# A change to a kernel

A Trainium2 kernel in raw Bass. Each change is traced through the code before it is run; then its result is given, and at the end why.

## The inputs

From the reference program:

~~~python
D_MODEL = 1024
BATCH = 1
SEQ = 512
DEPTH = 1
GRID_W = 64
CTX_LEN = 256
SSD_HEADS = 8
SSD_HEAD_DIM = 64
SSD_INNER = SSD_HEADS * SSD_HEAD_DIM
SSD_STATE = 64
SSD_GROUPS = 2
SSD_CONV = 5
SSD_XBC = SSD_INNER + 2 * SSD_GROUPS * SSD_STATE
SSD_COLS = SSD_INNER + SSD_XBC + 2 * SSD_HEADS
HG_HEADS = 4
HG_DK = 128
HG_DV = 128
HG_INNER = HG_HEADS * HG_DV
HG_COLS = 5 * HG_INNER
D_MIX = SSD_INNER + HG_INNER
IN_COLS = SSD_COLS + HG_COLS
CHUNK = 64
N_EXPERTS = 32
TOP_K = 4
D_FF = D_MODEL
SWIGLU_ALPHA = 1.702
SWIGLU_LIMIT = 7.0
MOE_BLOCK = 128
EPS = 1e-6
kernel_name = 'hybrid_ssd_hgrn2_moe_diffusion_block'
_drawn_inputs = setup_inputs
def setup_inputs(seed: int = 0) -> dict:
    key = jax.random.key(seed)
    ks = jax.random.split(key, 26)
    f32 = jnp.float32
    nrm = lambda k, shape, s: jax.random.normal(k, shape, f32) * s
    dt0 = jnp.exp(jax.random.uniform(ks[10], (DEPTH, 2, SSD_HEADS), f32, math.log(1e-3), math.log(1e-1)))
    return {
        'x': nrm(ks[0], (BATCH, SEQ, D_MODEL), 1.0),
        'c': nrm(ks[1], (BATCH, D_MODEL), 1.0),
        'ctx': nrm(ks[2], (BATCH, CTX_LEN, D_MODEL), 1.0),
        'c_ctx': nrm(ks[3], (D_MODEL,), 1.0),
        'ada_w': nrm(ks[4], (DEPTH, D_MODEL, 6 * D_MODEL), 0.5 * D_MODEL ** -0.5),
        'ada_b': nrm(ks[5], (DEPTH, 6 * D_MODEL), 0.02),
        'mix_pre_norm': 1.0 + nrm(ks[6], (DEPTH, D_MODEL), 0.02),
        'mix_post_norm': 1.0 + nrm(ks[7], (DEPTH, D_MODEL), 0.02),
        'w_in': nrm(ks[8], (DEPTH, D_MODEL, IN_COLS), D_MODEL ** -0.5),
        'w_out': nrm(ks[9], (DEPTH, D_MIX, D_MODEL), D_MIX ** -0.5),
        'ssd_conv_w': nrm(ks[11], (DEPTH, SSD_CONV, SSD_XBC), SSD_CONV ** -0.5),
        'ssd_conv_b': nrm(ks[12], (DEPTH, SSD_XBC), 0.02),
        'ssd_dt_bias': dt0 + jnp.log(-jnp.expm1(-dt0)),
        'ssd_a_log': jnp.log(jax.random.uniform(ks[13], (DEPTH, 2, SSD_HEADS), f32, 1.0, 16.0)),
        'ssd_d': 1.0 + nrm(ks[14], (DEPTH, SSD_HEADS), 0.1),
        'ssd_norm': 1.0 + nrm(ks[15], (DEPTH, SSD_INNER), 0.02),
        'hg_lb': 1.0 + nrm(ks[16], (DEPTH + 1, 2, HG_INNER), 0.1),
        'hg_norm': 1.0 + nrm(ks[17], (DEPTH, HG_INNER), 0.02),
        'ffn_pre_norm': 1.0 + nrm(ks[18], (DEPTH, D_MODEL), 0.02),
        'ffn_post_norm': 1.0 + nrm(ks[19], (DEPTH, D_MODEL), 0.02),
        'router_w': nrm(ks[20], (DEPTH, D_MODEL, N_EXPERTS), D_MODEL ** -0.5),
        'router_b': nrm(ks[21], (DEPTH, N_EXPERTS), 0.01),
        'moe_w1': nrm(ks[22], (DEPTH, N_EXPERTS, D_MODEL, 2 * D_FF), D_MODEL ** -0.5),
        'moe_b1': nrm(ks[23], (DEPTH, N_EXPERTS, 2 * D_FF), 0.02),
        'moe_w2': nrm(ks[24], (DEPTH, N_EXPERTS, D_FF, D_MODEL), D_FF ** -0.5),
        'moe_b2': nrm(ks[25], (DEPTH, N_EXPERTS, D_MODEL), 0.02),
    }
def setup_inputs(seed=0):
    import zlib
    import numpy as np
    out = dict(_drawn_inputs(seed))
    spreads = {}
    factors = {'ctx': 5.511,
     'c_ctx': 6.275,
     'mix_pre_norm': 2.938,
     'mix_post_norm': 3.113,
     'ssd_conv_b': 3.393,
     'ssd_norm': 4.904,
     'hg_lb': 8.0,
     'hg_norm': 5.884,
     'ffn_post_norm': 25.707,
     'router_b': 4.283,
     'moe_b1': 8.0,
     'moe_b2': 8.0,
     'ssd_d': 2.751}
    for name, (base, spread) in spreads.items():
        noise = np.random.default_rng([zlib.crc32(name.encode()), seed]).standard_normal(out[name].shape)
        drawn = base * np.exp(spread * noise) if base else spread * noise
        out[name] = __import__('jax').numpy.asarray(drawn.astype(out[name].dtype))
    for name, factor in factors.items():
        out[name] = (out[name] * factor).astype(out[name].dtype)
    return out
~~~

## The kernel

This version passes the check below. Parts that the changes do not touch are left out, as marked.

~~~python
from contextlib import ExitStack
import numpy as np
import concourse.bass as bass
from concourse import mybir
F32 = mybir.dt.float32
BF16 = mybir.dt.bfloat16
U32 = mybir.dt.uint32
ALU = mybir.AluOpType
ACT = mybir.ActivationFunctionType
AX = mybir.AxisListType.X
P = 128
D = 1024
KD = D // P
SEQ, CTX = 512, 256
GRID_W = 64
ROWS = SEQ // GRID_W
NL, NCX = SEQ // P, CTX // P
# ... lines 18 to 22 left out
HH, HD = 4, 128
HIN = HH * HD
NE, TOPK, DFF = 32, 4, 1024
ALPHA, LIMIT = 1.702, 7.0
EPS = 1e-6
# ... lines 28 to 37 left out
COL = dict(z=(0, SIN), xs=(SIN, SIN), bcd=(2 * SIN, XBC - SIN + 2 * SH),
           q=(SSD_COLS, HIN), ff=(SSD_COLS + HIN, HIN), fb=(SSD_COLS + 2 * HIN, HIN),
           v=(SSD_COLS + 3 * HIN, HIN), g=(SSD_COLS + 4 * HIN, HIN))
# ... lines 41 to 47 stand in the diff
HEAD = [("q", h) for h in range(HH)] + [("ff", 0), ("fb", 0)]
FILL = {(c, L): u for c, us in enumerate((
# ... lines 50 to 59 stand in the diff
TAIL = [("ada", j) for j in range(4, 12)]
# ... lines 61 to 71 stand in the diff
    CC[_n] = slice(_o, _o + _w)
    _o += _w
NCC = _o
RR, _o = {}, 0
for _n, _w in (("lbraw", 2048), ("snorm", 512), ("hnorm", 512), ("dtb", 16), ("alog", 16), ("dsk", 8), ("rb", 32),
# ... lines 77 to 91 left out
    m.append(np.eye(P, dtype=bool))
# ... lines 93 to 124 left out
def program(nc, x, ctx_in, cols, rows, w_ada, w_in, w_out, w_rt, w1, w2, bb, cf_in, cu_in, rc_in, out):
    with ExitStack() as es:
        sems = {}
        def sem(n):
            if n not in sems:
                sems[n] = es.enter_context(nc.semaphore(n))
            return sems[n]
        def sb(n, shape, dt=F32):
            return es.enter_context(nc.sbuf_tensor(n, shape, dt))
        cf = sb("cf", [P, NCF])
        cu = sb("cu", [P, 7, P], U32)
        ident, le, ge, gt, lt, ones, iota = [cf[:, i * P:(i + 1) * P] for i in range(7)]
        colv = sb("colv", [P, NCC])
        rowv = sb("rowv", [P, NSM])
        row = {n: rowv[:, RR[n] - RR["snorm"]:RR[n] - RR["snorm"] + w] for n, w in
               (("snorm", 512), ("hnorm", 512), ("dtb", 16), ("alog", 16), ("dsk", 8), ("rb", 32))}
        sc = sb("sc", [P, KD, 32])
        mcol = sb("mcol", [P, 16, 2])
        mf = sb("mf", [P, 16])
        arow = sb("arow", [P, 512])
# ... lines 145 to 150 stand in the diff
        eal = sb("eal", [P, 16])
        ARENA = 48152
        arena = sb("arena", [P, ARENA])
# ... lines 154 to 167 left out
        W = {r: at(o, 4096, "p (k n) -> p k n", k=KD) for r, o in (("A", W0), ("B", W0 + 4096), ("C", S0))}
# ... lines 169 to 173 left out
        qT = at(QV0, 2048, "p (h t) -> p h t", h=HH)
# ... lines 175 to 189 left out
        osb = la[:, 0]
        zz = at(LA0 + 2048, 2048, "p (c n) -> p c n", c=NL)
        gg = at(K0, 2048, "p (c n) -> p c n", c=NL)
# ... lines 193 to 198 left out
        ys = at(T0 + 3584, 1024, "p (b n) -> p b n", b=2)
        yt = at(T0 + 5120, 512)
        junk2 = at(T0 + 4608, 1024)
        mixT = at(QV0, 4096, "p (k t) -> p k t", k=KD)
# ... lines 203 to 258 left out
        cnt_u = sb("cnt_u", [1, 2], U32)
        eid = sb("eid", [1, NCOL], U32)
        ixH, ixL = [sb(n, [P, 2], U32) for n in ("ixH", "ixL")]
        spH, spL = [sb(n, [P, 1], U32) for n in ("spH", "spL")]
        ones3 = sb("ones3", [35, P], BF16)
        pall = es.enter_context(nc.psum_tensor("pall", [P, 8, 512], F32))
        ps = [pall[:, b, :] for b in range(8)]
# ... lines 266 to 271 left out
        def perm(ap, c=None):
            v = ap.rearrange("p (r g) -> p g r", g=GRID_W)
            n = GRID_W // NL
            return v if c is None else v[:, c * n:(c + 1) * n, :]
        def heads(ap, w=64):
            return ap.unsqueeze(2).to_broadcast([ap.shape[0], ap.shape[1], w])
        def chained(eng):
            n = {}
            def done(ins, s):
                ins.then_inc(sem(s), 1)
                n[s] = n.get(s, 0) + 1
# ... lines 283 to 289 stand in the diff
            return kk[:, d, c - 1 + 2 * d]
        block = es.enter_context(nc.Block())
        @block.sync
        def _(sp):
            nc.sync.dma_start(cf[:], cf_in).then_inc(sem("consts_in"), 16)
            nc.sync.dma_start(colv[:], cols).then_inc(sem("consts_in"), 16)
            def load_x(b):
                src = ctx_in if b == 0 else x[(b - 1) * 2 * P:b * 2 * P, :]
                nc.sync.dma_start(xt[:, 2 * b:2 * b + 2, :], src.rearrange("(b p) n -> p b n", p=P)).then_inc(sem(f"x_in{b}"), 16)
            def load(i):
                name, j = LOADS[i]
                for p in BEFORE[name, j] if i >= 4 else ():
                    sp.wait_ge(sem("unit_done"), LAST[p] + 1)
                if name == "ada":
                    b, l = j // 4, j % 4
                    src = w_ada[256 * l:256 * l + 256, 2048 * b:2048 * b + 2048]
                    to = adaw[:, l] if b == 0 else Wk[ROOM[name, j]]
                elif name == "out":
                    src = w_out[:, j * 512:(j + 1) * 512]
                    to = W[ROOM[name, j]]
                else:
                    src = w_in[:, COL[name][0]:COL[name][0] + COL[name][1]]
                    to = W[ROOM[name, j]][:, :, 0:src.shape[1]]
                nc.sync.dma_start(to, src.rearrange("(k p) n -> p k n", p=P)).then_inc(sem(f"ada_in{i}" if i < 4 else f"w_in{ROOM[name, j]}"), 16)
                if LOADS[i - 2] in (("ada", 7), ("ada", 11)):
                    b = LOADS[i - 2][1] // 4 - 1
                    sp.wait_ge(sem("unit_read"), NU[LOADS[i - 2]] + 1)
                    for g in range(4):
                        nc.sync.dma_start(ada_d[4 * b + g:4 * b + g + 1, :], arow[32 * g:32 * g + 1, :]).then_inc(sem("ada_out"), 16)
# ... lines 319 to 337 left out
            sp.wait_ge(sem("mix_read"), 2 * NL)
            sp.wait_ge(sem("ada_out"), 16 * len(TAIL))
# ... lines 340 to 349 left out
            def load_slot(s, e):
                if s < 16:
                    h, k = s % 8 // 4, s % 4
                    src = w1[e, k * 256:(k + 1) * 256, h * 1024:(h + 1) * 1024]
                else:
                    src = w2[e, (s - 16) * 256:(s - 15) * 256, :]
                nc.sync.dma_start(wr[s], src.rearrange("a (k p) n -> p (a k) n", p=P)).then_inc(sem(f"slot_in{s}"), 16)
# ... lines 357 to 361 left out
            sp.wait_ge(sem("unit_done"), NU["z", NL - 1] + 1)
# ... lines 363 to 369 left out
            for c in range(NL):
# ... lines 371 to 374 left out
                if c == 1:
                    sp.wait_ge(sem("unit_done"), len(UNITS))
# ... lines 377 to 423 left out
        def _(pe):
            mm = nc.tensor.matmul
            tp = nc.tensor.transpose
            def unit(u):
                name, j = u
                i = AT[group(u)]
                if i < 4:
# ... lines 431 to 441 stand in the diff
                            last = mm(b[32 * g:32 * g + 32, :], sc[:, 2 * l + k, :], w[:, k, g * 512:(g + 1) * 512],
                                      start=2 * l + k == 0, stop=2 * l + k == KD - 1)
                    last.then_inc(sem("unit_done"), 1)
# ... lines 445 to 451 stand in the diff
                            lhs = hT[:, k, t * P:(t + 1) * P] if t < NCX else hN[:, k, (t - NCX) * P:(t - NCX + 1) * P]
# ... lines 453 to 456 left out
                for k in range(KD):
                    if u == ("q", 0):
                        pe.wait_ge(sem("h_mod"), k + 1)
                    if name in ("ff", "fb", "v", "g"):
# ... lines 461 to 467 left out
                    elif name in ("xl", "bl", "cl"):
                        a = dict(x=j * P, b=0, c=P)[name[0]]
                        o, lhs, rhs = b, w[:, k, a:a + P], hN[:, k, :]
                    elif name in ("xc", "bc"):
                        a = dict(x=j * P, b=0)[name[0]]
                        o, lhs, rhs = b[:, 0:CTX], w[:, k, a:a + P], hT[:, k, 0:CTX]
                    else:
                        o, lhs, rhs = b, mixT[:, k, j * P:(j + 1) * P], w[:, k, :]
                    last = mm(o, lhs, rhs, start=k == 0, stop=k == KD - 1)
                last.then_inc(sem("unit_done"), 1)
            def ada_turn():
                pe.wait_ge(sem("unit_read"), 4)
# ... lines 480 to 503 left out
            def sums(c):
# ... lines 505 to 507 left out
                for d in range(2):
                    for h in range(HH):
                        sl = slice(h * HD, (h + 1) * HD)
# ... lines 511 to 513 left out
            for c in range(NL):
# ... lines 515 to 521 left out
                for L in range(8):
# ... lines 523 to 537 left out
                    if L == 3:
                        pe.wait_ge(sem("unit_read"), NU["v", c] + 1)
                        pe.wait_ge(sem("hkw"), HSUM[c + 1])
                        for d in HDIRS[c]:
                            for h in range(HH):
                                sl = slice(h * HD, (h + 1) * HD)
# ... lines 544 to 550 left out
                for h in range(HH):
                    sl = slice(h * HD, (h + 1) * HD)
# ... lines 553 to 556 left out
            back = list(BACK1)
            n = HSUM[NL]
            for d in range(2):
                for t in range(NCX):
# ... lines 561 to 567 left out
                    unit(back.pop(0))
                pe.wait_ge(sem("hkw"), n)
                for h in range(HH):
                    sl = slice(h * HD, (h + 1) * HD)
                    for t in range(NCX):
                        last = mm(ps[4 + d][:, sl], kc[:, d, t, sl], vv[:, NL + t, sl], start=t == 0, stop=t == NCX - 1)
                last.then_inc(sem("hctx_done"), 1)
            unit(back.pop(0))
            pe.wait_ge(sem("o_sum"), 1)
            pe.wait_ge(sem("ho_read"), NL)
            for c in range(NL):
                if c >= 2:
                    pe.wait_ge(sem("o_sum"), c)
                for h in range(HH):
                    sl = slice(h * HD, (h + 1) * HD)
# ... lines 583 to 589 stand in the diff
            LG = dts[:, 1]
            for d in range(2):
                sl = slice(8 * d, 8 * d + 8)
                mm(ps[7][:, 48 * d:48 * d + 48].rearrange("p (t n) -> p t n", n=8), (gt, lt)[d], LG[:, :, sl], start=True, stop=False)
                mm(ps[7][:, 48 * d + 8 * d:48 * d + 8 * d + 8], ones, LG[:, 1 - d, sl], start=False, stop=True)
                mm(ps[7][:, 256 + 32 * d:288 + 32 * d].rearrange("p (c n) -> p c n", n=8), (le, ge)[d], LG[:, NCX:, sl],
# ... lines 596 to 599 left out
            for t in range(NT):
                o = CX0 + t * P if t < NCX else (t - NCX) * P
                if t >= 2:
                    pe.wait_ge(sem("xs_read"), t - 1)
                for m in range(5):
# ... lines 605 to 611 stand in the diff
                if t == 0:
                    continue
# ... lines 614 to 616 left out
                for g in range(SG):
                    o = ps[6 + d][64 * g:64 * g + 64, 0:256]
                    sl, sv = slice(64 * g, 64 * g + 64), slice(256 * g, 256 * g + 256)
                    if t == 1:
                        mm(o, Bt[:, 0, sl], vw[:, (n - 1) % 2, sv], start=True, stop=False)
                        last = mm(o, Bt[:, 1, sl], vw[:, n % 2, sv], start=False, stop=True)
                    else:
                        last = mm(o, Bt[:, t, sl], vw[:, n % 2, sv], start=True, stop=True)
                last.then_inc(sem("su_done"), 1)
# ... lines 626 to 633 stand in the diff
                d, hf = q4 // 2, q4 % 2
                m = 4 * c + q4
                if m >= 2:
                    pe.wait_ge(sem("se_read"), m - 1)
                for h in range(4):
                    a = 8 * d + 4 * hf + h
# ... lines 640 to 655 stand in the diff
                decays(c, 1)
                if c:
                    pe.wait_ge(sem("sy_read"), c)
                for g in range(SG):
                    gs = slice(64 * g, 64 * g + 64)
                    last = mm(ps[3 + 3 * g][:, 0:P], BT[gs, sl], CT[gs, sl], start=True, stop=True)
# ... lines 662 to 669 left out
                for g in range(SG):
                    gs = slice(64 * g, 64 * g + 64)
# ... lines 672 to 679 stand in the diff
            for _ in range(4):
                unit(outs.pop(0))
            pe.wait_ge(sem("post_in"), 112)
            for c in range(NL):
                for _ in range(min(2, len(outs))):
                    unit(outs.pop(0))
                pe.wait_ge(sem("xn_ready"), c + 1)
                for h in range(2):
# ... lines 688 to 690 left out
                    for m in range(4):
                        last = tp(ps[5 + n % 2][:, m * P:(m + 1) * P], x1n[:, c, (4 * h + m) * P:(4 * h + m + 1) * P], ident)
# ... lines 693 to 849 left out
        def _(act):
            A = nc.scalar.activation
            done = chained(act)
            act.wait_ge(sem("consts_in"), 32)
            act.wait_ge(sem("mod_ready"), 1)
            A(sc[:, :, 0:2], colv[:, CC["c"]].rearrange("p (k s) -> p k s", s=2), ACT.Silu).then_inc(sem("sc_ready"), 1)
# ... lines 856 to 862 stand in the diff
                            act.wait_ge(sem("unit_read"), NU[u])
                        act.sem_inc(sem("unit_read"), 1)
                        return
                    if j > 3:
# ... lines 867 to 873 stand in the diff
                elif name == "q":
                    i = A(qT[:, j, :], b, ACT.Silu)
                elif name == "v":
                    i = A(vv[:, j, :], b, ACT.Copy)
                elif name in ("xl", "bl", "cl", "xc", "bc"):
                    m = dict(x=j, b=4, c=5)[name[0]]
                    if CONVS.index(m) >= 2:
                        act.wait_ge(sem("conv_done"), CONVS.index(m) - 1)
                    else:
                        act.wait_ge(sem("raw_zeroed"), 1)
                    i = A(raw[:, m % 2, 2:2 + SEQ], b, ACT.Copy) if name[1] == "l" else \
                        A(raw[:, m % 2, 6 + SEQ:6 + SEQ + CTX], b[:, 0:CTX], ACT.Copy)
                elif name == "dt":
                    i = A(dts[:, 0].rearrange("p t n -> p (t n)"), b[:, 0:NT * 16], ACT.Copy)
                elif name == "g":
                    i = A(gg[:, j, :], b, ACT.Silu)
                elif name == "z":
                    i = A(zz[:, j, :], b, ACT.Silu)
                else:
                    i = A(mt[:, j, (name == "out1") * 512:(name == "out1") * 512 + 512], b, ACT.Copy)
                i.then_inc(sem("unit_read"), 1)
            def square_x(t):
# ... lines 896 to 898 left out
                A(ss[:, 2, t:t + 1], ss[:, 1, t:t + 1], ACT.Sqrt).then_inc(sem("r_rt"), 1)
            def order_x(t):
                for h in range(2):
# ... lines 902 to 904 left out
                    src = ps[5 + n % 2].rearrange("p (k r g) -> p k r g", k=4, r=2)
# ... lines 906 to 924 left out
            for u in HEAD:
                read(u)
# ... lines 927 to 929 left out
            def sums(c):
                if c:
                    act.wait_ge(sem("e_sub"), 7 * c)
                for d in range(2):
                    act.wait_ge(sem("g_done"), 2 * c + d + 1)
                    A(Gs[:, d].rearrange("p h t -> p (h t)"), ps[3 + d], ACT.Copy).then_inc(sem("g_copied"), 1)
            def level(c, L):
                act.wait_ge(sem("e_sub"), 7 * c + L + 1)
                e = EE[:, (8 * c + L) % 2].rearrange("p w h t -> p (w h t)")
# ... lines 939 to 943 left out
            for c in range(NL):
# ... lines 945 to 947 left out
                    A(eG[:, d].rearrange("p h t -> p (h t)"), ps[3 + d], ACT.Exp).then_inc(sem("g_read"), 1)
                for L in range(8):
                    if L + 1 < 7:
                        level(c, L + 1)
                    for f in range(5):
                        if (c, f) in FILL and FREAD[f] == L:
                            read(FILL[c, f])
                    if L == 2:
                        act.wait_ge(sem("heq"), 2 * (c + 1))
# ... lines 957 to 959 left out
                    if L == 3 and c + 1 < NL:
                        log_decay(c + 1)
                    if L == 4:
                        for d in HDIRS[c]:
                            act.wait_ge(sem("hu_done"), HSUM[c] + HDIRS[c].index(d) + 1)
                            A(kk[:, d, c, :], ps[3 + d], ACT.Copy).then_inc(sem("hu_read"), 1)
# ... lines 966 to 969 left out
                A(vv[:, c, :], ps[7], ACT.Copy).then_inc(sem("ho_read"), 1)
            act.wait_ge(sem("f_ready"), 2 * NT)
            A(lac, lac, ACT.Ln).then_inc(sem("la_ready"), 1)
            back = list(BACK1)
            n = HSUM[NL]
            for m in range(2 * NCX):
# ... lines 976 to 980 left out
                read(back.pop(0))
# ... lines 982 to 985 left out
            A(eal[:], row["alog"], ACT.Exp).then_inc(sem("dt_log"), 1)
            def smooth(j):
# ... lines 988 to 998 stand in the diff
            for d in range(2):
                A(t3[:, :, 8 * d:8 * d + 8], ps[7][:, 48 * d:48 * d + 48].rearrange("p (t n) -> p t n", n=8), ACT.Exp)
                src = ps[7][:, 256 + 32 * d:288 + 32 * d].rearrange("p (c n) -> p c n", n=8)
# ... lines 1002 to 1008 stand in the diff
                    for q4 in range(4):
# ... lines 1010 to 1013 left out
                if c:
                    act.wait_ge(sem("y_gated"), c)
# ... lines 1016 to 1029 stand in the diff
            for c in range(NL):
                for j, (s, src) in enumerate((("m", mt), ("n", x1))):
                    if s == "m":
                        act.wait_ge(sem("unit_read"), NU["out1", c] + 1)
                    if s == "n":
                        act.wait_ge(sem("x1_ready"), c + 1)
                    done(A(junk2, src[:, c, :], ACT.Square, accum_out=ss[:, 0, c:c + 1]), "r_sq")
                    act.wait_ge(sem("r_ms"), NT + 2 * c + j + 1)
                    A(ss[:, 2, c:c + 1], ss[:, 1, c:c + 1], ACT.Sqrt).then_inc(sem("r_rt"), 1)
                    if s == "m" and outs:
                        read(outs.pop(0))
                        read(outs.pop(0))
            act.wait_ge(sem("route_step"), 2)
            A(xrank, ps[1][0:NE, :], ACT.Copy).then_inc(sem("route_kept"), 1)
            act.wait_ge(sem("route_step"), 4)
            A(kmt, ps[4][0:NE, :], ACT.Copy).then_inc(sem("route_kept"), 1)
# ... lines 1046 to 1066 left out
            def keep_heavy(hf, n):
                act.wait_ge(sem("act_turned"), n + 1)
                A(aT[:, 4 * hf:4 * hf + 4, :].rearrange("p k t -> p (k t)"), ps[6 + hf], ACT.Copy).then_inc(sem("aT_ready"), 1)
            def keep_light(hf, n):
                act.wait_ge(sem("act_turned"), n + 1)
                A(aTL[:, 4 * hf:4 * hf + 4, :].rearrange("p (g j) t -> p g j t", g=2),
                  ps[6 + hf][:, 0:256].rearrange("p (j g t) -> p g j t", j=2, g=2), ACT.Copy).then_inc(sem("aT_ready"), 1)
# ... lines 1074 to 1076 left out
            with act.Fori(0, blocks) as i:
# ... lines 1078 to 1084 left out
                A(yv, pall[:, 4:6, :].rearrange("p b n -> p (b n)"), ACT.Copy).then_inc(sem("y_ready"), 1)
# ... lines 1086 to 1095 left out
                A(yv[:, 0:512], ps[4], ACT.Copy).then_inc(sem("y_ready"), 1)
            for c in range(NL):
                act.wait_ge(sem("f_sum"), c + 1)
                done(A(junk2, fo[:, c % 2], ACT.Square, accum_out=ss[:, 0, c:c + 1]), "r_sq")
                act.wait_ge(sem("r_ms"), NT + 2 * NL + c + 1)
                A(ss[:, 2, c:c + 1], ss[:, 1, c:c + 1], ACT.Sqrt).then_inc(sem("r_rt"), 1)
        @block.vector
        def _(v):
# ... lines 1104 to 1110 stand in the diff
            done(v.memset(sc[:], 0.0), "mod_ready")
            v.memset(ones3[:], 1.0)
            def norm_x(t):
                mean("r", slice(t, t + 1), D, t + 1)
                done(ts(xt[:, t, :], xt[:, t, :], ss[:, 1, t:t + 1], None, ALU.mult), "x_normed")
            def store_x(t):
                for h in range(2):
                    v.wait_ge(sem("x_turned"), 2 * t + h + 1)
                    ks = slice(4 * h, 4 * h + 4)
                    to = hT[:, ks, t * P:(t + 1) * P] if t < NCX else hN[:, ks, (t - NCX) * P:(t - NCX + 1) * P]
                    done(cp(to, ps[5 + (2 * t + h) % 2].rearrange("p (k t) -> p k t", k=4)), "h_read")
# ... lines 1122 to 1131 left out
            done(stt(Am[:], mcol[:, 8:16, :], 1.0, heads(colv[:, CC["mpre"]], 2), ALU.add, ALU.mult), "mod_ready")
# ... lines 1133 to 1151 left out
            def forget(u):
                d, j = int(u[0] == "fb"), u[1]
                v.wait_ge(sem("unit_read"), NU[u] + 1)
# ... lines 1155 to 1158 left out
            for u in HEAD:
                if u[0] == "q":
                    v.wait_ge(sem("unit_read"), NU[u] + 1)
# ... lines 1162 to 1173 left out
            for c in range(NL):
# ... lines 1175 to 1192 left out
                def multiply(L, lv):
                    s = LEVELS[L]
                    v.wait_ge(sem("e_exp"), 7 * c + L + 1)
# ... lines 1196 to 1201 left out
                def keep(L, lv):
                    v.wait_ge(sem("level_done"), lv + 1)
                    src = ps[5 + lv % 2].rearrange("p (h t) -> p h t", h=HH)
# ... lines 1205 to 1216 left out
                for L in range(8):
# ... lines 1218 to 1228 left out
                    if L == 1:
                        v.wait_ge(sem("hd_done"), HSUM[c + 1])
                        for d in range(2):
                            v.wait_ge(sem("g_read"), 2 * c + d + 1)
                            cp(ea[:, d, c, :], eG[:, d, :, (P - 1, 0)[d]])
                            tt(la[:, d, c, :].rearrange("p (h t) -> p h t", h=HH), eG[:, d], qT[:, :, cs], ALU.mult).then_inc(sem("heq"), 1)
# ... lines 1235 to 1252 left out
            v.wait_ge(sem("unit_read"), NU["dt", 0] + 1)
# ... lines 1254 to 1261 left out
            for j in range(NL - 1):
                for d, c in ((0, j), (1, NL - 1 - j)):
                    for h in range(HH):
                        sl = slice(h * HD, (h + 1) * HD)
                        last = stt(kk[:, d, c, sl], state(d, c)[:, sl], ea[:, d, c, h:h + 1], kk[:, d, c, sl], ALU.mult, ALU.add)
                done(last, "v_chain" if j < NL - 2 else "o_sum")
            for c in range(NL):
                v.wait_ge(sem("hs_done"), c + 1)
                done(tt(osb[:, c], ps[6 + c % 2], vv[:, c], ALU.add), "o_sum")
            for j, m in enumerate(CONVS):
                v.wait_ge(sem("unit_read"), NU[{4: ("bc", 0), 5: ("cl", 0)}.get(m, ("xc", m))] + 1)
                conv(m)
                if j == 1:
                    v.wait_ge(sem("dt_log"), 3)
                    done(tt(dt_, dt_, t3, ALU.add), "dt_ready")
                    done(stt(lg_, dt_, -1.0, eal[:].unsqueeze(1).to_broadcast([P, NT, 16]), ALU.mult, ALU.mult), "dt_ready")
            for t in range(NT):
                v.wait_ge(sem("xs_turned"), t + 1)
                cp(xs[:, t, :], ps[3 + 2 * (t % 2)])
                done(cp(Bt[:, t, :], ps[4 + 2 * (t % 2)][:, 0:P]), "xs_read")
# ... lines 1282 to 1286 left out
            def weigh(n):
                d, t = STEPS[n]
# ... lines 1289 to 1294 stand in the diff
            for n, (d, t) in enumerate(STEPS):
                if n >= 1 and n + 1 < len(STEPS):
# ... lines 1297 to 1299 left out
                v.wait_ge(sem("su_done"), got + 1)
                if t == 1:
                    done(cp(SS[:, d, d * (NL - 1), :], ps[6 + d][:, 0:256]), "su_read")
                else:
                    c = t - NCX
                    to = SS[:, d, c + 1 - 2 * d, :]
                    for g in range(SG):
                        gs = slice(64 * g, 64 * g + 64)
                        last = tt(split(to[gs]), split(SS[gs, d, c, :]), heads(tot[gs, 0, c, 8 * d + 4 * g:8 * d + 4 * g + 4]), ALU.mult)
# ... lines 1309 to 1314 stand in the diff
                done(tt(y, y, yt, ALU.add), "v_chain")
                v.wait_ge(sem("unit_read"), NU["z", c] + 1)
# ... lines 1317 to 1339 stand in the diff
                    t = NCX + c
                    for q4 in range(5):
                        if q4 < 4:
# ... lines 1343 to 1345 left out
                            for h in range(4):
                                a = 8 * d + 4 * hf + h
                                last = ts(ES[:, d, 4 * hf + h, :], ps[4 + m % 2][:, h * P:(h + 1) * P], tot[:, 1, c, a:a + 1], 0.0,
# ... lines 1349 to 1361 left out
                            e = ES[:, d, 4 * hf:4 * hf + 4, :]
                            done(tt(e, e, CB[:, d, hf, :].unsqueeze(1).to_broadcast([P, 4, P]), ALU.mult), "sst")
# ... lines 1364 to 1373 stand in the diff
                            o = slice(256 * g, 256 * g + 256)
                            a = 8 * d + 4 * g
                            last = tt(split((y, yt)[d][:, o]), split(ps[7 if g == 0 else 3][:, 256 * d:256 * d + 256]),
                                      heads(tot[:, 2, c, a:a + 4]), ALU.mult)
# ... lines 1378 to 1385 stand in the diff
            done(tt(gw, gw, pst[:, 2:4], ALU.mult), "gw_ready")
            done(tt(mf[:], mf[:], colv[:, CC["adb"]][:, 24:40], ALU.add), "v_chain")
            done(stt(Af[:], mf[:, 8:16], 1.0, colv[:, CC["fpre"]], ALU.add, ALU.mult), "v_chain")
            v.wait_ge(sem("rc_in"), 16)
            for to, src in ((identb, ident), (leb, le), (onesb, ones), (offH, rcv["offh"]), (offL, rcv["offl"])):
                cp(to, src)
            for to, src in ((rselH, rcv["heavy"]), (rselL, rcv["light"])):
                last = cp(to.rearrange("p c w -> p (c w)"), src)
            done(last, "v_chain")
            v.wait_ge(sem("res_in"), 16)
            for c in range(NL):
                mean("r", slice(c, c + 1), D, NT + 2 * c + 1)
                done(stt(mt[:, c], mt[:, c], ss[:, 1, c:c + 1], gw[:, 0], ALU.mult, ALU.mult), "v_chain")
                done(tt(x1[:, c], x1[:, c], mt[:, c], ALU.add), "x1_ready")
                mean("r", slice(c, c + 1), D, NT + 2 * c + 2)
                done(ts(x1n[:, c], x1[:, c], ss[:, 1, c:c + 1], None, ALU.mult), "xn_ready")
                for h in range(2):
                    v.wait_ge(sem("hx_turned"), 2 * c + h + 1)
                    for m in range(4):
                        k = 4 * h + m
                        last = ts(hxT[:, c % 2, k, :], ps[5 + (2 * c + h) % 2][:, m * P:(m + 1) * P], Af[:, k:k + 1],
# ... lines 1407 to 1425 left out
            done(nc.vector.tensor_reduce(order, cmp, AX, ALU.add), "v_chain")
# ... lines 1427 to 1469 left out
            def swiglu(b, w, n):
# ... lines 1471 to 1473 left out
                ts(g3, u[:, :, :, 0], LIMIT, None, ALU.min).then_inc(sem("glu_ready"), 1)
                ts(l3, u[:, :, :, 1], LIMIT, -LIMIT, ALU.min, ALU.max).then_inc(sem("u_read"), 1)
                v.wait_ge(sem("glu_ready"), n)
                v.wait_ge(sem("u_read"), n)
                stt(l3, l3, 1.0, g3, ALU.add, ALU.mult).then_inc(sem("lin_ready"), 1)
# ... lines 1479 to 1486 left out
            done(nc.vector.tensor_reduce(gsum[:].rearrange("p c a -> p (c a)"), gate[:], AX, ALU.add), "v_chain")
            done(nc.vector.reciprocal(gsum[:], gsum[:]), "v_chain")
            done(tt(gate[:], gate[:], gsum[:].to_broadcast([P, NL, TOPK]), ALU.mult), "v_chain")
            with v.Fori(0, blocks) as i:
                v.wait_ge(sem("heavy_moved"), i + 1)
                v.wait_ge(sem("idx_ready"), 2 * i + 1)
                cp(spH[:], ixH[:, 1:2]).then_inc(sem("sp_ready"), 1)
# ... lines 1494 to 1502 left out
                cp(spL[:], ixL[:, 1:2]).then_inc(sem("sp_ready"), 1)
# ... lines 1504 to 1562 left out
def kernel(x, c, ctx, c_ctx, ada_w, ada_b, mix_pre_norm, mix_post_norm, w_in, w_out, ssd_conv_w, ssd_conv_b, ssd_dt_bias,
# ... lines 1564 to 1569 left out
    def col(a):
# ... lines 1571 to 1590 left out
~~~

## The check

Each version is built for the chip and then run in the instruction-level simulator with its race detector on. The run must end, and the outputs must be finite and agree with the reference within bounds. A version can fail by a data race, a semaphore race, a deadlock, NaN or inf, wrong values, a read of memory that it has not written, or a refusal by the build. The simulator fills memory that was never written with NaN and refuses most reads of bytes that still belong to an earlier tile.

## Change 1, to the kernel above

~~~diff
--- before.py
+++ after.py
@@ -41,7 +41,7 @@
 LOADS = [("ada", j) for j in range(4)] + [("q", 0), ("ff", 0), ("fb", 0), ("v", 0), ("ada", 4), ("bcd", 0), ("xs", 0)] + \
         [("ada", j) for j in range(5, 12)] + [("g", 0), ("z", 0), ("out", 0), ("out", 1)]
 AT = {n: i for i, n in enumerate(LOADS)}
-ROOM = dict(zip(LOADS[4:], "ABCAACB" + "BA" * 3 + "B" + "ABAB"))
+ROOM = dict(zip(LOADS[4:], "ABCAACB" + "A" * 7 + "ABAB"))
 ROUND = {u: 1 + sum(ROOM[p] == ROOM[u] for p in LOADS[4:AT[u]]) for u in LOADS[4:]}
 BEFORE = {u: [p for p in LOADS[4:AT[u]] if ROOM[p] == ROOM[u]][-1:] for u in LOADS[4:]}
 FIRST = [("ada", j) for j in range(4)]
@@ -50,10 +50,12 @@
     (("ff", 1), ("fb", 1), ("v", 0), None, ("v", 1)),
     (("ff", 2), ("fb", 2), ("v", 2), None, ("v", 3)),
     (("ff", 3), ("fb", 3), ("v", 4), None, ("v", 5)),
-    (("fb", 4), ("fb", 5), ("ff", 4), ("ff", 5)))) for L, u in enumerate(us) if u}
-FREAD = {0: 1, 1: 1, 2: 3, 3: 3, 4: 5}
+    (("fb", 4), ("fb", 5), ("ff", 4), ("ff", 5), ("ada", 4), None, ("ada", 5)))) for L, u in enumerate(us) if u}
+FREAD = {0: 1, 1: 1, 2: 3, 3: 3, 4: 5, 6: 7}
 FDONE = {0: 2, 1: 2, 2: 4, 3: 4}
-BACK1 = [("dt", 0), ("bl", 0), ("bc", 0), ("cl", 0)] + [(n, m) for m in range(4) for n in ("xl", "xc")]
+BACK1 = [("dt", 0), ("bl", 0), ("ada", 6), ("bc", 0), ("cl", 0), ("ada", 7)]
+for _m in range(4):
+    BACK1 += [("xl", _m), ("xc", _m), ("ada", 8 + _m)]
 CONVS = [4, 5, 0, 1, 2, 3]
 BACK_G = [("g", t) for t in range(NL)]
 BACK_Z = [("z", t) for t in range(NL)]
@@ -61,11 +63,15 @@
 HDIRS = [[0], [0, 1], [0, 1], [1]]
 HSUM = [0, 1, 3, 5, 6]
 OUTS = [(n, t) for t in range(NL) for n in ("out0", "out1")]
-UNITS = FIRST + HEAD + list(FILL.values()) + BACK1 + TAIL + BACK_G + BACK_Z + OUTS
+UNITS = FIRST + HEAD + list(FILL.values()) + BACK1 + BACK_G + BACK_Z + OUTS
 NU = {u: i for i, u in enumerate(UNITS)}
 def group(u):
     n = {"xl": "xs", "xc": "xs", "bl": "bcd", "bc": "bcd", "cl": "bcd", "dt": "bcd"}.get(u[0], u[0])
     return u if n == "ada" else ("out", int(n[3])) if n.startswith("out") else (n, 0)
+TWO = range(NU["fb", 4], NU["out0", 0])
+BANK = {u: 2 * (j > 3) if n == "ada" else i % 2 if i in TWO else i % 3 for u, i in NU.items() for n, j in (u,)}
+FREED = {u: max((i for w, i in NU.items() if BANK[w] == BANK[u] and i < NU[u] - (u[1] % 4 if u[0] == "ada" else 0)), default=-1)
+         for u in UNITS}
 LAST = {group(u): NU[u] for u in UNITS}
 CC, _o = {}, 0
 for _n, _w in (("c", 16), ("mpre", 8), ("fpre", 8), ("cw", 30), ("cb", 6), ("adb", 48)):
@@ -145,6 +151,7 @@
         Am = sb("Am", [P, KD, 2])
         Af = sb("Af", [P, KD])
         ss = sb("ss", [P, 3, 8])
+        so = sb("so", [P, 3, NL * HH])
         dts = sb("dts", [P, 5, NT, 16])
         ea = sb("ea", [P, 2, NL, HH])
         tot = sb("tot", [P, 3, NL, 16])
@@ -283,7 +290,7 @@
                 eng.wait_ge(sem(s), n[s])
             return done
         STEPS = [(0, 0), (0, 1), (1, 0), (1, 1)] + [s for t in range(NL - 1) for s in ((0, NCX + t), (1, NT - 1 - t))]
-        MIXES = [(k, c) for c in range(NL) for k in "oy"]
+        MIXES = [(k, c) for k in "oy" for c in range(NL)]
         def state(d, c):
             if c == (0, NL - 1)[d]:
                 return vv[:, NL + d]
@@ -431,11 +438,11 @@
                     pe.wait_ge(sem(f"ada_in{i}"), 16)
                 else:
                     pe.wait_ge(sem(f"w_in{ROOM[group(u)]}"), 16 * ROUND[group(u)])
-                if NU[u] >= 3 and not (name == "ada" and j % 4):
-                    pe.wait_ge(sem("unit_read"), NU[u] - 2)
+                if FREED[u] >= 0:
+                    pe.wait_ge(sem("unit_read"), FREED[u] + 1)
                 if name == "ada":
                     l = j % 4
-                    b = ps[NU["ada", j - l] % 3]
+                    b = ps[BANK[u]]
                     w = adaw[:, l] if j < 4 else Wk[ROOM[u]]
                     for k in range(2):
                         for g in range(4):
@@ -445,7 +452,7 @@
                     return
                 if u == ("dt", 0):
                     pe.wait_ge(sem("hn_mod"), 1)
-                w, b = W[ROOM[group(u)]], ps[NU[u] % 3]
+                w, b = W[ROOM[group(u)]], ps[BANK[u]]
                 if name == "dt":
                     for t in range(NT):
                         for k in range(KD):
@@ -583,7 +590,7 @@
                     for d in range(2):
                         last = mm(ps[6 + c % 2][:, sl], la[:, d, c, sl], state(d, c)[:, sl], start=d == 0, stop=d == 1)
                 last.then_inc(sem("hs_done"), 1)
-            for u in back + TAIL:
+            for u in back:
                 unit(u)
             pe.wait_ge(sem("o_sum"), NL + 1)
             pe.wait_ge(sem("dt_ready"), 3)
@@ -605,7 +612,16 @@
                     b = ps[3 + 2 * (t % 2)][:, m * P:(m + 1) * P] if m < 4 else ps[4 + 2 * (t % 2)][:, 0:P]
                     last = tp(b, cv[:, m, o:o + P], ident)
                 last.then_inc(sem("xs_turned"), 1)
-            back = BACK_G + BACK_Z
+            def turn_out(n):
+                k, c = MIXES[n]
+                pe.wait_ge(sem("mix_ready"), n + 1)
+                if n:
+                    pe.wait_ge(sem("mix_read"), n)
+                src = osb[:, c] if k == "o" else ys[:, c % 2]
+                for m in range(4):
+                    last = tp(ps[2][:, m * P:(m + 1) * P], src[:, m * P:(m + 1) * P], ident)
+                last.then_inc(sem("mix_turned"), 1)
+            back = BACK_G + BACK_Z[:1]
             pe.wait_ge(sem("xs_read"), NT)
             done = 0
             for n, (d, t) in enumerate(STEPS):
@@ -626,8 +642,8 @@
                 done += 1
                 if t > 1 and back:
                     unit(back.pop(0))
-            for u in back:
-                unit(u)
+                if done >= 5:
+                    turn_out(done - 5)
             pe.wait_ge(sem("su_read"), done)
             BT, CT = cv[:, 4], cv[:, 5]
             def decays(c, q4):
@@ -640,16 +656,6 @@
                     last = mm(ps[4 + m % 2][:, h * P:(h + 1) * P], LG[:, NCX + c, a:a + 1].to_broadcast([P, P]), (le, ge)[d],
                               start=True, stop=True)
                 last.then_inc(sem("se_done"), 1)
-            def turn_out(n):
-                k, c = MIXES[n]
-                pe.wait_ge(sem("mix_ready"), n + 1)
-                if n >= 2:
-                    pe.wait_ge(sem("mix_read"), n - 1)
-                src = osb[:, c] if k == "o" else ys[:, c % 2]
-                for m in range(4):
-                    last = tp(ps[n % 2][:, m * P:(m + 1) * P], src[:, m * P:(m + 1) * P], ident)
-                last.then_inc(sem("mix_turned"), 1)
-            pe.wait_ge(sem("unit_read"), NU[BACK_Z[-1]] + 1)
             for c in range(NL):
                 sl = slice(c * P, (c + 1) * P)
                 decays(c, 0)
@@ -672,8 +678,10 @@
                     for d in range(2):
                         last = mm(ps[7 if g == 0 else 3][:, 256 * d:256 * d + 256], CT[gs, sl], SS[gs, d, c, :], start=True, stop=True)
                 last.then_inc(sem("sy_done"), 1)
-                for n in range(max(2 * c - 1, 0), 2 * c + 1):
-                    turn_out(n)
+                if c + 1 < NL:
+                    unit(("z", c + 1))
+                if c:
+                    turn_out(NL + c - 1)
             turn_out(2 * NL - 1)
             pe.wait_ge(sem("mix_read"), 2 * NL)
             outs = list(OUTS)
@@ -856,7 +864,7 @@
             def read(u):
                 name, j = u
                 act.wait_ge(sem("unit_done"), NU[u] + 1)
-                b = ps[NU[u] % 3]
+                b = ps[BANK[u]]
                 if name == "ada":
                     if j % 4 != 3:
                         if NU[u]:
@@ -867,7 +875,7 @@
                         act.wait_ge(sem("arow_turned"), 1)
                     if j > 7:
                         act.wait_ge(sem("ada_out"), 16 * 4)
-                    i = A(arow[:], ps[NU["ada", j - 3] % 3], ACT.Copy)
+                    i = A(arow[:], b, ACT.Copy)
                 elif name in ("ff", "fb"):
                     d = int(name == "fb")
                     i = A(kk[:, d, j, :] if j < NL else kc[:, d, j - NL, :], b, ACT.Sigmoid)
@@ -988,11 +996,12 @@
                 act.wait_ge(sem("conv_done"), j + 1)
                 A(cv[:, CONVS[j]], cv[:, CONVS[j]], ACT.Silu).then_inc(sem("cv_ready"), 1)
             for m in range(4):
+                while back[0] != ("xl", m):
+                    read(back.pop(0))
                 read(back.pop(0))
                 read(back.pop(0))
                 smooth(m)
-            for u in TAIL:
-                read(u)
+            read(back.pop(0))
             smooth(4)
             smooth(5)
             act.wait_ge(sem("sdec_done"), 1)
@@ -1002,7 +1011,14 @@
                 A(tot[:, 1, :, 8 * d:8 * d + 8], src, ACT.Copy)
                 A(tot[:, 2, :, 8 * d:8 * d + 8], src, ACT.Exp)
             A(tot[:, 0].rearrange("p c n -> p (c n)"), ps[7][:, 128:192], ACT.Exp).then_inc(sem("sdec_exp"), 1)
-            for u in BACK_G + BACK_Z:
+            act.wait_ge(sem("o_sum"), NL + 1)
+            for c in range(NL):
+                for h in range(HH):
+                    sl = slice(h * HD, (h + 1) * HD)
+                    done(A(junk2[:, sl], osb[:, c, sl], ACT.Square, accum_out=so[:, 0, c * HH + h:c * HH + h + 1]), "o_sq")
+            act.wait_ge(sem("o_ms"), 1)
+            A(so[:, 2], so[:, 1], ACT.Sqrt).then_inc(sem("o_rt"), 1)
+            for u in BACK_G + BACK_Z[:1]:
                 read(u)
             for c in range(NL + 1):
                 if c < NL:
@@ -1016,14 +1032,8 @@
                     done(A(junk2[:, 0:SIN], ys[:, (c - 1) % 2], ACT.Square, accum_out=ss[:, 0, 3 + c:4 + c]), "y_sq")
                     act.wait_ge(sem("y_ms"), c)
                     A(ss[:, 2, 3 + c:4 + c], ss[:, 1, 3 + c:4 + c], ACT.Sqrt).then_inc(sem("y_rt"), 1)
-                if c < NL:
-                    if c:
-                        act.wait_ge(sem("mix_ready"), 2 * c - 1)
-                    for h in range(HH):
-                        sl = slice(h * HD, (h + 1) * HD)
-                        done(A(junk2[:, sl], osb[:, c, sl], ACT.Square, accum_out=ss[:, 0, h:h + 1]), "o_sq")
-                    act.wait_ge(sem("o_ms"), c + 1)
-                    A(ss[:, 2, 0:HH], ss[:, 1, 0:HH], ACT.Sqrt).then_inc(sem("o_rt"), 1)
+                if c + 1 < NL:
+                    read(("z", c + 1))
             outs = list(OUTS)
             read(outs.pop(0))
             read(outs.pop(0))
@@ -1104,7 +1114,7 @@
             tt, ts, stt, cp = nc.vector.tensor_tensor, nc.vector.tensor_scalar, nc.vector.scalar_tensor_tensor, nc.vector.tensor_copy
             done = chained(v)
             def mean(s, col, width, count):
-                v.wait_ge(sem(f"{s}_sq"), count * (col.stop - col.start if s == "o" else 1))
+                v.wait_ge(sem(f"{s}_sq"), count)
                 done(ts(ss[:, 1, col], ss[:, 0, col], 1.0 / width, EPS, ALU.mult, ALU.add), f"{s}_ms")
                 v.wait_ge(sem(f"{s}_rt"), count)
                 done(nc.vector.reciprocal(ss[:, 1, col], ss[:, 2, col]), "v_chain")
@@ -1289,6 +1299,27 @@
                 if n >= 2:
                     v.wait_ge(sem("su_done"), used[n - 2])
                 done(tt(split(vw[:, n % 2]), split(xs[:, t]), heads(wt[:, t, 8 * d:8 * d + 8]), ALU.mult), "svw")
+            def norm_o():
+                v.wait_ge(sem("o_sq"), NL * HH)
+                done(ts(so[:, 1], so[:, 0], 1.0 / HD, EPS, ALU.mult, ALU.add), "o_ms")
+                v.wait_ge(sem("o_rt"), 1)
+                done(nc.vector.reciprocal(so[:, 1], so[:, 2]), "v_chain")
+            def finish_o(c):
+                for h in range(HH):
+                    sl = slice(h * HD, (h + 1) * HD)
+                    last = stt(osb[:, c, sl], osb[:, c, sl], so[:, 1, c * HH + h:c * HH + h + 1], row["hnorm"][:, sl], ALU.mult, ALU.mult)
+                done(last, "v_chain")
+                v.wait_ge(sem("unit_read"), NU["g", c] + 1)
+                done(tt(osb[:, c], osb[:, c], gg[:, c], ALU.mult), "mix_ready")
+            def store_out(n):
+                k, c = MIXES[n]
+                v.wait_ge(sem("mix_turned"), n + 1)
+                if k == "y":
+                    last = cp(mixT[:, 0:4, c * P:(c + 1) * P], ps[2].rearrange("p (m t) -> p m t", m=4))
+                else:
+                    for m in range(4):
+                        last = cp(perm(mixT[:, 4 + m, :], c), ps[2][:, m * P:(m + 1) * P].rearrange("p (g r) -> p g r", r=ROWS))
+                done(last, "mix_read")
             weigh(0)
             weigh(1)
             got = 0
@@ -1309,6 +1340,13 @@
                     done(last, "v_chain")
                     done(tt(to, to, ps[6 + d][:, 0:256], ALU.add), "su_read")
                 got += 1
+                if got == 3:
+                    norm_o()
+                if 4 <= got < 8:
+                    finish_o(got - 4)
+                if got >= 6:
+                    store_out(got - 6)
+            store_out(NL - 1)
             def finish_y(c):
                 y = ys[:, c % 2]
                 done(tt(split(yt), split(xs[:, NCX + c]), heads(row["dsk"]), ALU.mult), "v_chain")
@@ -1317,23 +1355,6 @@
                 done(tt(y, y, zz[:, c], ALU.mult), "y_gated")
                 mean("y", slice(4 + c, 5 + c), SIN, c + 1)
                 done(stt(y, y, ss[:, 1, 4 + c:5 + c], row["snorm"], ALU.mult, ALU.mult), "mix_ready")
-            def finish_o(c):
-                mean("o", slice(0, HH), HD, c + 1)
-                for h in range(HH):
-                    sl = slice(h * HD, (h + 1) * HD)
-                    last = stt(osb[:, c, sl], osb[:, c, sl], ss[:, 1, h:h + 1], row["hnorm"][:, sl], ALU.mult, ALU.mult)
-                done(last, "v_chain")
-                v.wait_ge(sem("unit_read"), NU["g", c] + 1)
-                done(tt(osb[:, c], osb[:, c], gg[:, c], ALU.mult), "mix_ready")
-            def store_out(n):
-                k, c = MIXES[n]
-                v.wait_ge(sem("mix_turned"), n + 1)
-                if k == "y":
-                    last = cp(mixT[:, 0:4, c * P:(c + 1) * P], ps[n % 2].rearrange("p (m t) -> p m t", m=4))
-                else:
-                    for m in range(4):
-                        last = cp(perm(mixT[:, 4 + m, :], c), ps[n % 2][:, m * P:(m + 1) * P].rearrange("p (g r) -> p g r", r=ROWS))
-                done(last, "mix_read")
             v.wait_ge(sem("su_done"), 8)
             for c in range(NL + 1):
                 if c < NL:
@@ -1364,10 +1385,9 @@
                 if c:
                     finish_y(c - 1)
                 if c < NL:
-                    finish_o(c)
                     v.wait_ge(sem("sy_done"), c + 1)
                     if c >= 2:
-                        v.wait_ge(sem("mix_turned"), 2 * c - 2)
+                        v.wait_ge(sem("mix_turned"), NL + c - 1)
                     y = ys[:, c % 2]
                     for g in range(SG):
                         for d in range(2):
@@ -1378,8 +1398,8 @@
                     done(last, "v_chain")
                     done(tt(y, y, yt, ALU.add), "v_chain")
                     done(tt(y, y, ps[6], ALU.add), "sy_read")
-                    for n in range(max(2 * c - 1, 0), 2 * c + 1):
-                        store_out(n)
+                    if c:
+                        store_out(NL + c - 1)
             store_out(2 * NL - 1)
             v.wait_ge(sem("post_in"), 112)
             done(tt(gw, gw, pst[:, 0:2], ALU.add), "v_chain")
~~~

### Trace

1. Hunks in order.
- `ROOM`: ada5 to ada11 all go to room A.
- `FILL`, `FREAD`, `BACK1`: ada4 at (3,4), ada5 at (3,6), `FREAD[6]=7`, ada6 to ada11 spread through `BACK1`.
- `UNITS` drops TAIL. `BANK` and `FREED` are new; ada4 and later take PSUM bank 2.
- `so` is a new [P,3,16] tile. `MIXES` puts all o before all y.
- PE `unit` waits by `FREED` and uses `ps[BANK[u]]`. TAIL leaves the PE tail; `turn_out` moves earlier and uses `ps[2]`. z1 to z3 move into the y loop.
- ACT `read` uses `BANK`. The conv loop reads ada units between xl/xc pairs. Squares of `osb` are taken up front into `so`.
- DVE `mean` is simplified. `norm_o`, `finish_o` and `store_out` move into the STEPS loop; `mix_turned` and `mix_read` counts change.

2. Unit numbers.
- ada0-3 = 0-3, q = 4-7, ff0 = 8, fb0 = 9.
- FILL row 0 is 10-13, row 1 is 14-17, row 2 is 18-21.
- Row 3 is fb4 22, fb5 23, ff4 24, ff5 25, ada4 26, ada5 27.
- BACK1: dt 28, bl 29, ada6 30, bc 31, cl 32, ada7 33, xl0 34, xc0 35, ada8 36, xl1 37, xc1 38, ada9 39, xl2 40, xc2 41, ada10 42, xl3 43, xc3 44, ada11 45.
- g is 46-49, z is 50-53, outs are 54-61.

3. Are the loads of room A ordered? ada4 waits for v5 (`LAST` = 21) to be done, ada5 for ada4, ada6 for ada5, up to g after ada11. `ROUND` counts the same sequence, so each `w_inA` wait matches its load. At load 15 (ada9), SP waits `unit_read` 34, then stores `arow`. At load 19 (z) it waits 46. `BEFORE` gives ada9 only ada8, which needs neither store, so no cycle arises here.

4. Does `FREED` protect each bank?
- fb4 is bank 0, previous owner 21, wait 22. fb5 is bank 1, owner 19, wait 20. ff4 waits 23, ff5 waits 24.
- ada4 is bank 2, owner 20, wait 21. ada5 has limit 26, owner 20 again.
- ada6 has limit 28, so its owner is ada5 (27): wait 28. ada7 has limit 30: wait 28.
- ada8's owner is 33: wait 34, which is the copy into `arow`.
- dt has owner 24, bl 25, bc 29, cl 28.
- out0 tile 0 has owner 52 and out1 tile 0 has owner 53. The third out unit has owner 45 and follows `mix_read` 8.

The banks are covered if `unit_read` really counts every unit.

5. Does ACT raise `unit_read` once for every unit? In `read`, a partial ada unit does `act.wait_ge(sem("unit_read"), NU[u])` and then `act.sem_inc(sem("unit_read"), 1)`. The units read in the main loop come from:

`for f in range(5): if (c, f) in FILL and FREAD[f] == L: read(FILL[c, f])`

No hunk touches these lines. For c = 0, f runs 0, 1, 2, 4: ff1, fb1, v0, v1 are all read. For c = 3, f runs 0 to 4: fb4, fb5 at L = 1; ff4, ff5 at L = 3; ada4 at L = 5. The key (3,6) would need f = 6, which `range(5)` never yields. The entry `6: 7` in `FREAD` is thus never consulted here, and L = 7 reads nothing. The diff adds no other read of ada5: the later lists start from `BACK1`, which begins with dt. The omitted ACT lines are unchanged from a version where ada5 was read through TAIL.

6. The counter is followed from there. After the main loop ACT has read units 0 to 26, so `unit_read` is 27. Then `back = list(BACK1)` and four trips of `for m in range(2 * NCX)` pop dt, bl, ada6, bc.
- dt: waits `unit_done` 29, copies, `unit_read` becomes 28.
- bl: waits 30, copies, `unit_read` becomes 29.
- ada6: waits `unit_done` 31, then `wait_ge(unit_read, 30)`.

Only ACT's `read` raises this semaphore in the printed lines, and ACT is standing on the wait. It holds 29 for ever.

7. Could PE stop earlier, or rescue it? Where PE issues the FILL units is left out. If it issues (3,6), `unit_done` counts 28 through ada5; dt waits 25, bl 26, ada6 28, the last met once dt is read. PE gets through ada6, and ACT still needs 30. If PE also skips ada5, `unit_done` is one short as well, and ACT stops no later in its list. Neither form supplies the missing read increment.

8. Does the short count release anything too early first? A missing increment makes `unit_read` lower than intended, so FREED waits, `forget` and the DVE waits only pass later. DVE's `NU["dt", 0] + 1` = 29 is met after bl, past the dt copy it needs. No race is created before the stop.

9. Remaining places.
- `turn_out(0)` writes `ps[2]` after `mix_ready` 1, which follows `unit_read` 47, past ada11's copy. Each later turn waits `mix_read` n, so the single bank is safe.
- STEPS has 10 entries. Two context steps per direction give one `su` between them, so `got` reaches 8: `norm_o` at 3, `finish_o` 0-3 at 4-7, `store_out` 0-2 at 6-8, then 3. PE turns 0-3 at `done` 5-8. PE's `turn_out(0)` after the fifth step needs `finish_o(0)` after got = 4, which exists.
- In the y loop `store_out(NL + c - 1)` pairs with PE's `turn_out(NL + c - 1)`. The reuse of `ys` at c = 2 waits `mix_turned` 5, which is the turn of y0.
- `so` adds 192 bytes per partition. Its `[P,1]` slices are fp32 in SBUF, legal scalar operands.
- The o squares are 16 increments of `o_sq` against a wait for `NL * HH` = 16.

10. Weighing. These side places close as far as the printed lines go. The missing read of ada5 does not: the loop bound of five excludes key 6, leaving ACT at ada6 with 29 against 30. DVE and PE then wait on ACT, and SP on `unit_read` 34. This happens on every schedule and before any output is written. The forecast is a hang.

Verdict before the run: it deadlocks (chance of passing: 4 in 100).

### Result

The version deadlocked.

~~~text
DeadlockException: Deadlock detected!
simulate(): machine quiescent with 44 timeline(s) still parked — deadlock:
  core 0 I-1322: parked on SemWait { wait: SyncWait { sync_type: semaphore, id: 118, ant_name: Some("unit_read"), wait_mode: sem_ge_imm, wait_value: Some(30), wait_reg: None }, receive_overhead_ns: 29 }
  core 0 I-2638: parked on SemWait { wait: SyncWait { sync_type: semaphore, id: 118, ant_name: Some("unit_read"), wait_mode: sem_ge_imm, wait_value: Some(30), wait_reg: None }, receive_overhead_ns: 4 }
  core 0 I-3658: parked on SemWait { wait: SyncWait { sync_type: semaphore, id: 184, ant_name: Some("hd_exp"), wait_mode: sem_ge_imm, wait_value: Some(10), wait_reg: None }, receive_overhead_ns: 7 }
[cut]
~~~

## Trying a fix

Step 5 found it. The two waits for unit_read 30 fit ACT at ada6 and PE at bc, whose FREED is 29; the list is cut. The new FILL key (3, 6) needs its read, so the loop bound must include 6; the hd_exp wait likely follows.

~~~diff
--- before.py
+++ after.py
@@ -958,5 +958,5 @@
                     if L + 1 < 7:
                         level(c, L + 1)
-                    for f in range(5):
+                    for f in range(7):
                         if (c, f) in FILL and FREAD[f] == L:
                             read(FILL[c, f])
~~~

With key 6 visited, ACT reads ada5 at L = 7 of chunk 3, and unit_read is 28 before dt and 30 before ada6. Keys 5 are absent from FILL, so FREAD is never asked for them. ACT's wait there needs only PE's ada5 and a count of 27. The risk is a second fault behind the first, since the moved o squares and mixT stores share the arena with tiles whose lines are left out. Chance of passing: 72 in 100.

The patched version passed the check.

The run confirms that reading ada5 was the whole repair: the patched version finished, with outputs in bounds and no race reported; it was not run on a chip. The patch cures the fault by supplying the missing increment, adds no wait beyond that unit's own, and gives up no part of the change. The forecast guessed at left-out arena lines; the check found no fault there. The printed code shows no other place to mend.

## Why change 1 failed

The rule is that a unit which PE issues must also be read once by ACT, because every later wait on `unit_read` is numbered by the unit's place in `UNITS`. The new `FILL` key had no such read. Before the change `range(5)` covered every key, and ada5 was read through `TAIL`. A chip would hang too (not run): the Trainium skill's page "Debugging Trainium Hangs" lists unsatisfiable semaphore waits as a cause.

The trace in hindsight. Step 5 decided it, and step 6 followed the count.

Step 10 is false in "SP on `unit_read` 34". Loads go through `load(i)`, and ada8 is load 14, one before the load that carries that wait. It needs ada7 done, `unit_done` 34, and PE has stopped at bc, unit 31, so SP cannot pass load 14.

Step 7 left open whether PE issues ada5, since those lines are left out. The first result settles it: ACT reaches its wait at ada6 only after `unit_done` 31, so PE did issue ada5. Step 9 named no second fault, which agrees with the patched version passing.

To carry over. When a change adds a key to a schedule table that several engine streams walk, check every loop bound that enumerates the keys, and count that each unit is both issued and read exactly once.
